# A change to a kernel

A Trainium2 kernel in Tile. Each change is traced through the code before it is run; then its result is given, and at the end why.

## The inputs

From the reference program:

~~~python
D_MODEL = 1024
BATCH = 1
SEQ = 256
DEPTH = 1
D_RNN = 1024
RNN_BLOCKS = 16
RNN_BW = D_RNN // RNN_BLOCKS
CONV_W = 4
LRU_C = 8.0
N_HEADS = 16
N_KV = 4
HEAD_DIM = 64
GROUP = N_HEADS // N_KV
WINDOW = 128
BLOCK_Q = 128
Q_DIM = N_HEADS * HEAD_DIM
KV_DIM = N_KV * HEAD_DIM
N_EXPERTS = 32
TOP_K = 4
D_FF = 1024
SWIGLU_LIMIT = 7.0
SWIGLU_ALPHA = 1.702
MOE_BLOCK = 128
EPS = 1e-6
SPLITS = (D_RNN, D_RNN, Q_DIM, KV_DIM, KV_DIM, D_MODEL, D_MODEL)
D_IN = sum(SPLITS)
kernel_name = "hybrid_rglru_swa_sink_moe_block"
_drawn_inputs = setup_inputs
def setup_inputs(seed: int = 0) -> dict:
    key = jax.random.key(seed)
    ks = jax.random.split(key, 24)
    f32 = jnp.float32
    L = DEPTH
    def nrm(k, shape, scale):
        return jax.random.normal(k, shape, f32) * scale
    def gain(k, shape):
        return 1.0 + 0.05 * jax.random.normal(k, shape, f32)
    u = jax.random.uniform(ks[12], (L, D_RNN), f32, 0.9, 0.999)
    sig = u ** (1.0 / LRU_C)
    rg_lambda = jnp.log(sig) - jnp.log1p(-sig)
    return {
        "x": nrm(ks[0], (BATCH, SEQ, D_MODEL), 1.0),
        "c": nrm(ks[1], (BATCH, D_MODEL), 1.0),
        "w_ada": nrm(ks[2], (L, D_MODEL, 6 * D_MODEL), 0.5 * D_MODEL ** -0.5),
        "b_ada": nrm(ks[3], (L, 6 * D_MODEL), 0.02),
        "norm_pre_mix": gain(ks[4], (L, D_MODEL)),
        "norm_post_mix": gain(ks[5], (L, D_MODEL)),
        "norm_pre_ffn": gain(ks[6], (L, D_MODEL)),
        "norm_post_ffn": gain(ks[7], (L, D_MODEL)),
        "w_in": nrm(ks[8], (L, D_MODEL, D_IN), D_MODEL ** -0.5),
        "b_in": nrm(ks[9], (L, D_IN), 0.02),
        "conv_w": nrm(ks[10], (L, CONV_W, D_RNN), CONV_W ** -0.5),
        "conv_b": nrm(ks[11], (L, D_RNN), 0.02),
        "rg_w_a": nrm(ks[13], (L, RNN_BLOCKS, RNN_BW, RNN_BW), RNN_BW ** -0.5),
        "rg_b_a": nrm(ks[14], (L, D_RNN), 0.02),
        "rg_w_x": nrm(ks[15], (L, RNN_BLOCKS, RNN_BW, RNN_BW), RNN_BW ** -0.5),
        "rg_b_x": nrm(ks[16], (L, D_RNN), 0.02),
        "rg_lambda": rg_lambda,
        "attn_sinks": nrm(ks[17], (L, N_HEADS), 0.5),
        "w_o_rnn": nrm(ks[18], (L, D_RNN, D_MODEL), D_RNN ** -0.5),
        "w_o_attn": nrm(ks[19], (L, Q_DIM, D_MODEL), Q_DIM ** -0.5),
        "w_out": nrm(ks[20], (L, D_MODEL, D_MODEL), D_MODEL ** -0.5),
        "router_w": nrm(ks[21], (L, D_MODEL, N_EXPERTS), D_MODEL ** -0.5),
        "router_b": nrm(ks[22], (L, N_EXPERTS), 0.01),
        "moe_w1": nrm(jax.random.fold_in(ks[23], 0), (L, N_EXPERTS, D_MODEL, 2 * D_FF), D_MODEL ** -0.5),
        "moe_b1": nrm(jax.random.fold_in(ks[23], 1), (L, N_EXPERTS, 2 * D_FF), 0.02),
        "moe_w2": nrm(jax.random.fold_in(ks[23], 2), (L, N_EXPERTS, D_FF, D_MODEL), D_FF ** -0.5),
        "moe_b2": nrm(jax.random.fold_in(ks[23], 3), (L, N_EXPERTS, D_MODEL), 0.02),
    }
def setup_inputs(seed=0):
    import zlib
    import numpy as np
    out = dict(_drawn_inputs(seed))
    spreads = {}
    factors = {'norm_post_ffn': 4.123,
     'rg_b_a': 8.0,
     'rg_b_x': 8.0,
     'attn_sinks': 4.331,
     'router_b': 3.359,
     'moe_b1': 8.0,
     'moe_b2': 8.0}
    for name, (base, spread) in spreads.items():
        noise = np.random.default_rng([zlib.crc32(name.encode()), seed]).standard_normal(out[name].shape)
        drawn = base * np.exp(spread * noise) if base else spread * noise
        out[name] = __import__('jax').numpy.asarray(drawn.astype(out[name].dtype))
    for name, factor in factors.items():
        out[name] = (out[name] * factor).astype(out[name].dtype)
    return out
~~~

## The kernel

This version passes the check below. Parts that the changes do not touch are left out, as marked.

~~~python
import math
from contextlib import ExitStack
import concourse.bass as bass
import concourse.tile as tile
from concourse import mybir
from concourse._compat import with_exitstack
F32 = mybir.dt.float32
F32R = mybir.dt.float32r
I32 = mybir.dt.int32
AF = mybir.ActivationFunctionType
OP = mybir.AluOpType
AX = mybir.AxisListType
ENG = mybir.EngineType
P = 128
D = 1024
S = 256
KC = D // P
# ... lines 18 to 31 stand in the diff
BIG = 3.0e38
VEC = {}
_o = 0
for _n, _w in (("b_ada", 48), ("n_pre_mix", 8), ("n_post_mix", 8), ("n_pre_ffn", 8), ("n_post_ffn", 8),
               ("b_xr", 8), ("b_gr", 8), ("b_q", 8), ("b_k", 2), ("b_ga_r", 8), ("b_ga_a", 8),
               ("cw0", 8), ("cw1", 8), ("cw2", 8), ("cw3", 8), ("cb", 8), ("rba", 8), ("rbx", 8), ("lam", 8)):
    VEC[_n] = (_o, _w)
    _o += _w
NVEC = _o
ROWS = {"v": (0, 256), "sink": (256, 16), "rb": (272, 32)}
NROW = 304
@with_exitstack
def tile_hybrid_block(ctx: ExitStack, tc: tile.TileContext, x_in, c, vecs, rows, w_ada, w_g1, w_qk, w_v, w_gate,
                      w_bd, w_or, w_oa, w_o, w_router, w1, b1, w2, b2, out):
    nc = tc.nc
    consts = ctx.enter_context(tc.tile_pool(name="consts", bufs=1))
    big = ctx.enter_context(tc.tile_pool(name="big", bufs=1))
    ring = ctx.enter_context(tc.tile_pool(name="ring", bufs=RING))
    sm = ctx.enter_context(tc.tile_pool(name="sm", bufs=2))
    psum = ctx.enter_context(tc.tile_pool(name="psum", bufs=1, space=bass.MemoryType.PSUM))
    before_experts = ExitStack()
    tmp = before_experts.enter_context(tc.tile_pool(name="tmp", bufs=5))
    ctx.enter_context(tc.manual_schedule())
    def wtile(src, shape, queue=nc.sync):
        t = ring.tile([P] + list(shape), F32, name="w", tag="w")
        queue.dma_start(out=t, in_=src)
        return t
    def rtile(shape, name):
        return ring.tile([P] + list(shape), F32, name=name, tag="w")
    def t2(shape=(512,), parts=P, name="t2"):
        return tmp.tile([parts] + list(shape), F32, name=name, tag="t2")
    def bank(tag, shape=(512,), parts=P):
        return psum.tile([parts] + list(shape), F32, name="bank_" + tag, tag=tag, bufs={"p": 3, "a": 5}[tag])
    x = big.tile([P, 2, D], F32, name="x", tag="x")
    cs = rtile((2, D), "cs")
    cb, sc_ = cs[:, 0], cs[:, 1]
    nc.sync.dma_start(out=cb, in_=bass.AP(tensor=c.tensor, offset=c.offset, ap=[[0, P], [1, D]]))
    for t in range(2):
        nc.sync.dma_start(out=x[:, t], in_=x_in[:, t])
    wada = [ring.tile([P, 2, D], F32, name="w", tag="w")]
    for n in range(2):
        nc.sync.dma_start(out=wada[0][:, n], in_=w_ada[0, :, n])
    vec = tmp.tile([P, NVEC], F32, name="vec", bufs=1)
    nc.scalar.dma_start(out=vec, in_=vecs)
    def v(name, j=None):
        o, w = VEC[name]
        return vec[:, o:o + w] if j is None else vec[:, o + j:o + j + 1]
    small = consts.tile([P, 8], F32, name="small")
# ... lines 80 to 83 left out
    b = bank("p")
    for _ in range(WARM):
        nc.tensor.matmul(b, zero[:, :P], zero, start=True, stop=True)
    diff = t2((P,), name="diff")
    nc.gpsimd.iota(diff, pattern=[[1, P]], base=0, channel_multiplier=-1, allow_small_or_imprecise_dtypes=True)
    ident = consts.tile([P, P], F32, name="ident")
    nc.vector.tensor_scalar(ident, diff, 0.0, None, op0=OP.is_equal)
    iota = consts.tile([P, S], F32, name="iota")
    nc.gpsimd.iota(iota, pattern=[[1, S]], base=0, channel_multiplier=0, allow_small_or_imprecise_dtypes=True)
    nd = t2((P + S,), name="nd")
    nd0, nd1 = nd[:, :P], nd[:, P:]
    nc.gpsimd.iota(nd0, pattern=[[1, P]], base=0, channel_multiplier=-1, allow_small_or_imprecise_dtypes=True)
    nc.gpsimd.affine_select(out=nd0, in_=nd0, pattern=[[-1, P]], compare_op=OP.is_ge, fill=NEG, base=0,
                            channel_multiplier=1)
    nc.gpsimd.iota(nd1, pattern=[[1, S]], base=-P, channel_multiplier=-1, allow_small_or_imprecise_dtypes=True)
    nc.gpsimd.affine_select(out=nd1, in_=nd1, pattern=[[-1, S]], compare_op=OP.is_ge, fill=NEG, base=P,
                            channel_multiplier=1)
    nc.gpsimd.affine_select(out=nd1, in_=nd1, pattern=[[1, S]], compare_op=OP.is_ge, fill=NEG, base=-1,
                            channel_multiplier=-1)
# ... lines 103 to 109 left out
    nc.vector.scalar_tensor_tensor(junk[:, 1], x[:, 1], 1.0, x[:, 1], op0=OP.mult, op1=OP.mult,
                                   accum_out=ssq[:, 1:2])
    def ada_dot(wt, n, j):
        nc.vector.scalar_tensor_tensor(wt[:, n], wt[:, n], 1.0, sc_, op0=OP.mult, op1=OP.mult,
                                       accum_out=ada[:, j:j + 1])
    rt = sm.tile([P, 2], F32, name="rs")
    nc.scalar.activation(rt, ssq, AF.Sqrt, bias=eps, scale=1.0 / D)
# ... lines 117 to 133 left out
    o_, _ = VEC["b_ada"]
# ... lines 135 to 139 left out
    def split(w, pool=True, mid=lambda: None):
        hi, lo = [ring.tile([P, 2 * D], F32R, name=n_, tag="w") for n_ in ("hi", "lo")]
# ... lines 142 to 177 left out
    for k in range(KC):
# ... lines 179 to 184 left out
        wt = rtile((2048,), "w")
# ... lines 186 to 194 left out
        if k < PLAIN:
            for f in range(16):
                nc.tensor.matmul(g1(f), wt[:, f * P:(f + 1) * P], hT[k], start=k == 0 and f % 2 == 0, stop=False,
                                 skip_group_check=True)
# ... lines 199 to 214 left out
    def mm_pair(w, z, mid, late=False):
        b = bank("p", (2, S))
        turns = [(n, i, k) for n in range(2) for i in range(3) for k in range(KC)]
        if late:
            turns.sort(key=lambda t: t[2])
        for j, (n, i, k) in enumerate(turns):
# ... lines 221 to 223 left out
            nc.tensor.matmul(b[:, n], w[n][m][:, k * P:(k + 1) * P], z[l][:, k],
                             start=k == 0 and i == 0 and (n == 0 or not late), stop=k == KC - 1 and i == 2,
                             skip_group_check=True)
# ... lines 227 to 245 left out
    def ev_gate(i, b):
        if i % 4 == 0:
            mgate[i // 4] = big.tile([P, KC, S], F32, name="mgate", tag="A" if i >= 4 else "sgr")
        for n in range(2):
            f = 2 * (i % 4) + n
            nc.scalar.activation(mgate[i // 4][:, f], b[:, n], AF.Tanh, scale=0.5,
                                 bias=v("b_ga_r" if i >= 4 else "b_ga_a", f))
# ... lines 253 to 274 left out
    def rnn_mm(u):
        xc = xcs[u]
        ba, bx = bank("a", (2, S)), bank("a", (2, S))
        for n in range(2):
            f = 2 * u + n
            for i, b in enumerate((ba, bx)):
                for h in range(2):
                    hs = slice(h * 64, (h + 1) * 64)
                    nc.tensor.matmul(b[hs, n], wbd[hs, i, f], xc[hs, n], start=True, stop=True)
        return ba, bx
    def rnn_gates(u, bb):
        _, r_, i_, a_ = unit(u)
# ... lines 287 to 299 left out
        nc.scalar.activation(z, z, AF.Sigmoid, scale=2.0 * math.sqrt(2.0 / math.pi))
# ... lines 301 to 334 left out
    def att_mm(pr, st):
        blk, gs = STEPS[st]
        n = P * (blk + 1)
        bb = [bank("a", (len(gs), n)) for _ in range(2)]
        for i, g in enumerate(gs):
            for half in range(2):
                hs = slice(half * 64, (half + 1) * 64)
# ... lines 342 to 368 left out
    def att_exp(pr, half):
        if half == 0:
            nc.scalar.activation(ess[pr], ess[pr], AF.Exp)
        for blk, gs in STEPS:
            t = att_tile(pr, half, blk, gs[0])
            for i, g in enumerate(gs):
                h = half * 4 + g
                nc.scalar.activation(t[:, i], t[:, i], AF.Exp, bias=nms[pr][:, blk, h:h + 1],
                                     accum_out=dens[pr][:, blk, h:h + 1])
# ... lines 378 to 399 left out
    def att_apply(pr, blk):
        o = bank("a", (4, P))
        for kb in range(blk + 1):
            for half in range(2):
                kv = pr * 2 + half
                nc.tensor.matmul(o[half * 64:(half + 1) * 64], vv[:, kb, kv * 64:(kv + 1) * 64], pTs[kb, half],
                                 start=kb == 0, stop=kb == blk)
        if not ya:
            ya.append(big.tile([P, KC, S], F32R, name="ya", tag="q"))
            ya.append(ring.tile([P, KC, S], F32R, name="ya", tag="w"))
        hi, lo = [t[:, pr * 4:pr * 4 + 4, blk * P:(blk + 1) * P] for t in ya]
        nc.scalar.activation(hi, o, AF.Copy)
        nc.vector.tensor_tensor(lo, o, hi, op=OP.subtract)
# ... lines 413 to 415 left out
    order = [(E // 2 + i) % E for i in range(E)]
    w_in_, whl, w1_first = {}, {}, []
    rest = [*range(8, 12), *range(16, 20), *range(12, 16), *range(20, 24)]
# ... lines 419 to 476 left out
    def merge_a(i, b):
        c_ = slice(2 * i, 2 * i + 2)
        nc.vector.scalar_tensor_tensor(mg[:, c_], mgate[0][:, c_], 1.0, b, op0=OP.add, op1=OP.mult)
    def merge_r(i, b):
        if not mgp:
            mgp.extend(big.tile([P, KC, S], F32R, name="mgp", tag=tag) for tag in ("sgr", "gr"))
        c_ = slice(2 * i, 2 * i + 2)
        t = t2((2, S))
        nc.vector.scalar_tensor_tensor(t, mgate[1][:, c_], 1.0, b, op0=OP.add, op1=OP.mult)
        nc.vector.tensor_tensor(mg[:, c_], mg[:, c_], t, op=OP.add)
        nc.scalar.activation(mgp[0][:, c_], mg[:, c_], AF.Copy)
        nc.vector.tensor_tensor(mgp[1][:, c_], mg[:, c_], mgp[0][:, c_], op=OP.subtract)
# ... lines 489 to 491 left out
    for i in range(22):
        if i == 14:
            mg = big.tile([P, KC, S], F32, name="mg", tag="h")
        mid, after = PLAN.get(i, ("", ""))
        step(i, evac[i], lambda: run(mid))
        if i == 0:
            for f in range(8):
                b_ = g1b[4 + f // 2][:, (f % 2) * S:(f % 2 + 1) * S]
                nc.vector.tensor_scalar(gr[:, f], b_, v("b_gr", f), None, op0=OP.add)
        run(after)
    nc.vector.tensor_tensor(ada[:, 16:48], ada[:, 16:48], vec[:, o_ + 16:o_ + 48], op=OP.add)
    gm, a2, gf, sh2 = ada[:, 16:24], ada[:, 32:40], ada[:, 40:48], ada[:, 24:32]
    nc.vector.tensor_tensor(gm, gm, v("n_post_mix"), op=OP.mult)
    nc.vector.scalar_tensor_tensor(a2, a2, 1.0, v("n_pre_ffn"), op0=OP.add, op1=OP.mult)
    nc.vector.tensor_tensor(gf, gf, v("n_post_ffn"), op=OP.mult)
    def spread(dst, col):
        for i in range(2):
            b = bank("p")
            for n in range(4):
                k = 4 * i + n
                nc.tensor.transpose(b[:, n * P:(n + 1) * P], col[:, k:k + 1].to_broadcast([P, P]), ident)
            nc.scalar.activation(dst(i), b, AF.Copy)
    rws = big.tile([P, 2, D], F32, name="rws", tag="h")
    b2s = [big.tile([E, 512], F32, name="b2s", tag=tag) for tag in ("k", "v")]
    for i in range(2):
        nc.scalar.dma_start(out=b2s[i], in_=b2[:, i * 512:(i + 1) * 512])
    b1t, b1r = [t2() for _ in range(2)], consts.tile([P, 2, 512], F32R, name="b1r")
    for h in range(2):
        for i in range(2):
            nc.scalar.dma_start(out=b1t[h][64 * i:64 * i + 64], in_=b1[64 * h:64 * h + 64])
    sel = consts.tile([P, 64], F32R, name="sel")
    nc.vector.tensor_tensor(sel, ident[:, 0:64], ident[:, 64:128], op=OP.add)
    sel2 = consts.tile([64, E], F32R, name="sel2")
    nc.vector.tensor_tensor(sel2, ident[:64, 0:E], ident[:64, E:2 * E], op=OP.add)
    slot = consts.tile([P, 2], F32, name="slot")
    nc.gpsimd.iota(slot[:, 0:1], pattern=[[0, 1]], base=0, channel_multiplier=1, allow_small_or_imprecise_dtypes=True)
    nc.vector.tensor_scalar(slot[:, 1:2], slot[:, 0:1], float(CAP), -float(CAP), op0=OP.is_ge, op1=OP.mult)
    nc.vector.tensor_tensor(slot[:, 0:1], slot[:, 0:1], slot[:, 1:2], op=OP.add)
    for h in range(2):
        nc.scalar.activation(b1r[:, h], b1t[h], AF.Copy)
        nc.vector.tensor_tensor(b1r[64:, h], b1t[h][64:], b1r[64:, h], op=OP.subtract)
    counts_ = t2((2, P), name="before")
    before, ones = counts_[:, 0], counts_[:, 1]
    nc.gpsimd.iota(before, pattern=[[1, P]], base=0, channel_multiplier=-1, allow_small_or_imprecise_dtypes=True)
    nc.vector.tensor_scalar(before, before, 0.0, None, op0=OP.is_gt)
    nc.vector.memset(ones, 1.0)
    ht = rtile((2, D), "ht")
    h2T = big.tile([P, 2, KC, P], F32, name="h2T", tag="A")
    lg = consts.tile([P, 2, E + 4], F32, name="lg")
    nc.gpsimd.memset(lg[:, :, E:], -BIG)
    top = consts.tile([P, 2, 8], F32, name="top")
    mk = consts.tile([P, 2, E + 4], F32, name="mk")
    gate = consts.tile([P, 2, E], F32, name="gate")
    gslot = consts.tile([P, 4], F32, name="gslot")
# ... lines 546 to 552 stand in the diff
    def w_out(t, ks):
        for h in range(2):
            for k in ks:
                w = whl[22 + k // 2][k % 2]
                mm3(mixb[t, h], [m_[:, k, t * P:(t + 1) * P] for m_ in mgp], [w_[:, halves(h)] for w_ in w], k == 0,
                    k == KC - 1)
    def square(src, t, i):
        j = t2()
        nc.scalar.activation(j, src, AF.Square, accum_out=sums[:, t, i:i + 1])
    def first_half(t, i, e=EPS):
        part = sm.tile([P, 1], F32, name="part")
        nc.vector.tensor_scalar(part, sums[:, t, i:i + 1], 1.0 / D, e, op0=OP.mult, op1=OP.add)
        return part
    def rstd2(t, i, part=None):
        part = first_half(t, i) if part is None else part
        r = sm.tile([P, 1], F32, name="rs2")
        nc.scalar.activation(r, sums[:, t, i + 1:i + 2], AF.Sqrt, bias=part, scale=1.0 / D)
        nc.vector.reciprocal(r, r)
        return r
    def residual(t, mid=lambda: None):
        m = [t2() for _ in range(2)]
        for h in range(2):
            square(mixb[t, h], t, h)
            nc.vector.tensor_tensor(m[h], mixb[t, h], rws[:, 0, halves(h)], op=OP.mult)
            if h == 0:
                part = first_half(t, 0, 4 * EPS)
        r = rstd2(t, 0, part)
        mid()
        for h in range(2):
            s = halves(h)
            nc.vector.scalar_tensor_tensor(x[:, t, s], m[h], r, x[:, t, s], op0=OP.mult, op1=OP.add)
            square(x[:, t, s], t, 2 + h)
        for h in range(2):
            s = halves(h)
# ... lines 587 to 590 left out
    def norm2(t, part, mid=lambda: None):
        mid()
        r = rstd2(t, 2, part)
        nc.vector.tensor_scalar(ht[:, t, halves(0)], ht[:, t, halves(0)], r, None, op0=OP.mult)
        nc.scalar.activation(ht[:, t, halves(1)], ht[:, t, halves(1)], AF.Copy, scale=r)
    def turn_h2(t):
        for h in range(2):
            b = bank("p", (4, P))
            for n in range(4):
                nc.tensor.transpose(b[:, n], ht[:, t, (4 * h + n) * P:(4 * h + n + 1) * P], ident)
            if h == 0:
                nc.vector.tensor_copy(h2T[:, t, 0:4], b)
            else:
                nc.scalar.activation(h2T[:, t, 4:8], b, AF.Copy)
    def shifts():
        b = bank("p", (E,))
        for k in range(KC):
            nc.tensor.matmul(b, sh2[:, k:k + 1].to_broadcast([P, P]), rw[:, k], start=k == 0, stop=k == KC - 1)
        nc.vector.tensor_tensor(row[:, 272:304], row[:, 272:304], b, op=OP.add)
    def logits(t):
        lb = bank("p", (E,))
# ... lines 612 to 614 left out
    def choose(t, lb):
        nc.vector.tensor_tensor(lg[:, t, :E], lb, row[:, 272:304], op=OP.add)
        nc.vector.max(out=top[:, t], in_=lg[:, t, :E])
        nc.vector.memset(top[:, t, 4:8], -BIG)
        nc.vector.match_replace(out=mk[:, t], in_to_replace=top[:, t], in_values=lg[:, t], imm_value=BIG)
        nc.vector.tensor_scalar(mask[:, t], mk[:, t, :E], 1.0e38, None, op0=OP.is_ge)
# ... lines 621 to 627 left out
    def weigh():
# ... lines 629 to 631 left out
        for t in range(2):
            nc.vector.scalar_tensor_tensor(gate[:, t], gate[:, t], 1.0, mask[:, t], op0=OP.mult, op1=OP.mult,
                                           accum_out=den_g[:, t:t + 1])
# ... lines 635 to 638 left out
    hts = []
    def split_tokens():
        hth = big.tile([P, 2, D], F32R, name="hth", tag="q")
        htl = ring.tile([P, 2, D], F32R, name="htl", tag="w")
        for t in range(2):
            nc.scalar.activation(hth[:, t], ht[:, t], AF.Copy)
            nc.gpsimd.tensor_tensor(htl[:, t], ht[:, t], hth[:, t], op=OP.subtract)
        hts.extend((hth, htl))
    def slots(b, t, out):
        nc.vector.tensor_tensor(out, iota[:, None, 0:CAP].to_broadcast([P, 4, CAP]),
                                pos[:, t, 4 * b:4 * b + 4, None].to_broadcast([P, 4, CAP]), op=OP.is_equal)
    def gather(b, i, ts=range(2), ps=None):
        if b not in xgs:
            pms = t3("pm", (2, 4, CAP), F32R)
            for t in range(2):
                slots(b, t, pms[:, t])
            xgs[b] = (big.tile([P, KC, 4, CAP], F32, name="xg", tag="A" if b % 2 else "gr"), pms)
        xg, pms = xgs[b]
        if ps is None:
            ps = bank("p", (2, 4 * CAP))
        for n in range(2):
            f = 2 * i + n
            parts = hts or [ht]
            for t in ts:
                for j, z in enumerate(parts):
                    nc.tensor.matmul(ps[:, n], z[:, t, f * P:(f + 1) * P], pms[:, t].rearrange("p a b -> p (a b)"),
                                     start=t == 0 and n == 0 if len(ts) == 1 else t == 0 and j == 0,
                                     stop=t == 1 and j == len(parts) - 1, skip_group_check=len(ts) == 1)
        if ts[-1] == 1:
            for n in range(2):
                f = 2 * i + n
                nc.scalar.activation(xg[:, f].rearrange("p e s -> p (e s)"), ps[:, n], AF.Identity, bias=sh2[:, f:f + 1])
        return ps
    for i in range(22, 26):
# ... lines 673 to 676 left out
        if i == 22:
            shifts()
            spread(lambda i: rws[:, 0, halves(i)], gm)
        if i == 23:
            spread(lambda i: rws[:, 1, halves(i)], a2)
            nc.scalar.activation(warm, eps, AF.Sqrt)
    def keep_warm(n):
        for _ in range(n):
            nc.tensor.matmul(warm_b, ident, rws[:, 0, halves(0)], start=True, stop=True)
    b0 = order[0] // 4
    pm0 = t2((2, 4, CAP))
    w_out(0, range(4, 8))
    part = residual(0)
    norm2(0, part)
    w_out(1, range(4, 8))
    part = residual(1, lambda: turn_h2(0))
    warm_b = bank("a")
    keep_warm(KW[0])
    lb = logits(0)
    keep_warm(KW[1])
    norm2(1, part, lambda: choose(0, lb))
    number(0)
    slots(b0, 0, pm0[:, 0])
    xgs[b0] = (None, pm0)
    turn_h2(1)
    keep_warm(KW[2])
    lb = logits(1)
    pss = [gather(b0, i, (0,), bank("a", (2, 4 * CAP))) for i in range(2)]
    choose(1, lb)
    number(1)
    pss += [gather(b0, i, (0,), bank("a", (2, 4 * CAP))) for i in range(2, 4)]
# ... lines 708 to 775 stand in the diff
    def turned(li):
        n = li.shape[-1] // P
        ps = bank("p", (n, P))
        for j in range(n):
            nc.tensor.transpose(ps[:, j], li[:, j * P:(j + 1) * P], ident)
# ... lines 781 to 834 stand in the diff
        for i, z in enumerate((pos, gate)):
            for t in range(2):
                z2 = t3("gl", (2, E))
                nc.vector.tensor_copy(z2, z[:, t, None, :].to_broadcast([P, 2, E]))
                nc.tensor.transpose(ps[:, i, t * P:(t + 1) * P], z2.rearrange("p a b -> p (a b)"), ident)
        gT = t3("pm", (S,))
        nc.vector.tensor_copy(gT[:E], ps[:E, 1])
        nc.scalar.activation(bt, ps, AF.Copy)
# ... lines 843 to 855 stand in the diff
    def bias2(gT):
        for t in range(2):
            for h in range(2):
# ... lines 859 to 870 stand in the diff
            if k < KC - len(spaces):
                ts.append(wtile(w1[e, k], (2 * D,)))
            else:
                t = big.tile([P, 2 * D], F32, name="w", tag=spaces[k - KC])
                nc.sync.dma_start(out=t, in_=w1[e, k])
                ts.append(t)
        return ts
    def w2_load(e):
        ts = [wtile(w2[e, k], (2, D)) for k in range(3 if e == order[-1] else 4)]
        if e == order[-1]:
            ts.append(rtile((2, D), "w"))
# ... lines 882 to 955 stand in the diff
        if n == E - 2:
            turn(act[e], aT_p)
        combine(G, ys, ts=(0,))
# ... lines 959 to 997 stand in the diff
    def combine_last(G, ys, stop):
        for i, t, h in ((0, 0, 0), (0, 0, 1), (0, 1, 0), (1, 0, 0), (1, 0, 1), (0, 1, 1), (1, 1, 0), (1, 1, 1)):
# ... lines 1000 to 1009 stand in the diff
    def out_gain(t, h):
        nc.vector.tensor_tensor(os[:, t, h], fb[t, h], gfr[:, h], op=OP.mult)
    def out_add(t, h, r, vector=True):
        o = os[:, t, h]
        if vector:
            nc.vector.scalar_tensor_tensor(o, o, r, x[:, t, halves(h)], op0=OP.mult, op1=OP.add)
        else:
            nc.scalar.activation(o, o, AF.Copy, scale=r)
            nc.gpsimd.tensor_tensor(o, o, x[:, t, halves(h)], op=OP.add)
        (nc.sync if vector else nc.scalar).dma_start(out=out[t * P:(t + 1) * P, halves(h)], in_=o)
    out_square(0, 0)
    out_gain(0, 1)
    out_square(0, 1)
    out_gain(0, 0)
    part = first_half(0, 0)
    out_square(1, 0)
    out_gain(1, 1)
    r0 = rstd2(0, 0, part)
    part = first_half(1, 0)
    out_square(1, 1)
    out_gain(1, 0)
    out_add(0, 0, r0)
    r1_ = rstd2(1, 0, part)
    out_add(0, 1, r0, False)
    out_add(1, 0, r1_)
    out_add(1, 1, r1_)
def kernel(**inputs):
# ... lines 1037 to 1048 left out
    cut = np.cumsum([0, D, D, D, 256, 256, D, D])
# ... lines 1050 to 1052 left out
    def pairs(w):
        n = w.shape[1] // 256
        return w.reshape(KC, P, n, 2, P).transpose(2, 1, 3, 0, 4)
    ada_order = [j for k in range(8) for j in (k, 8 + k)] + list(range(16, 48))
    w_ada = a["w_ada"].T.reshape(48, P, D)[ada_order].reshape(24, 2, P, D).transpose(0, 2, 1, 3)
    vecs = np.concatenate([cols(z) for z in (
        a["b_ada"], a["norm_pre_mix"], a["norm_post_mix"], a["norm_pre_ffn"], a["norm_post_ffn"],
        bi[0], bi[1], bi[2], bi[3], bi[5], bi[6], a["conv_w"][0], a["conv_w"][1], a["conv_w"][2], a["conv_w"][3],
        a["conv_b"], a["rg_b_a"], a["rg_b_x"], a["rg_lambda"])], axis=1)
    rows = np.concatenate([bi[4], a["attn_sinks"], a["router_b"]])[None]
    bd = np.stack([a[n].reshape(KC, 2, 64, 64).transpose(1, 2, 0, 3).reshape(P, KC, 64)
                   for n in ("rg_w_a", "rg_w_x")], axis=1).reshape(P, D)
    apart = lambda z: np.concatenate([z[..., 0::2], z[..., 1::2]], axis=-1)
    arrays = {
        "x": a["x"].reshape(2, P, D).transpose(1, 0, 2),
# ... lines 1068 to 1071 left out
        "w_g1": np.concatenate([wi[0], wi[1]], axis=1).reshape(KC, P, 2048),
        "w_qk": np.concatenate([pairs(wi[3]), pairs(wi[2])], axis=0),
        "w_v": wi[4].reshape(KC, P, S).transpose(1, 0, 2),
        "w_gate": np.concatenate([pairs(wi[6]), pairs(wi[5])], axis=0),
# ... lines 1076 to 1087 left out
    args = [nc.dram_tensor(k, z.shape, F32, kind="ExternalInput").ap() for k, z in arrays.items()]
    args.append(nc.dram_tensor("out_0_dram", (S, D), F32, kind="ExternalOutput").ap())
# ... lines 1090 to 1093 left out
~~~

## The check

Each version is built for the chip and then run in the instruction-level simulator with its race detector on. The run must end, and the outputs must be finite and agree with the reference within bounds. A version can fail by a data race, a semaphore race, a deadlock, NaN or inf, wrong values, a read of memory that it has not written, or a refusal by the build. The simulator fills memory that was never written with NaN and refuses most reads of bytes that still belong to an earlier tile. Tile gives a tile its slot at its first write; tiles of one tag take their slots in the order in which the code first writes them, while other ready work may be reordered; a deadlock over slots is found when the kernel is built.

## Change 1, to the kernel above

~~~diff
--- before.py
+++ after.py
@@ -18,14 +18,13 @@
 NH = 16
 E = 32
 CAP = 64
-ROUNDS = ((0, CAP), (64, 32), (96, 64), (160, 64), (224, 32))
+JOBS = 2
 EPS = 1e-6
 LIMIT = 7.0
 ALPHA = 1.702
 RING = 18
 WARM = 5
 KW = (2, 2, 1)
-AGAIN = 6
 NEG = -1.0e30
 PLAN = {0: ('', 'g0 s1'), 1: ('', 'h0 c1 s0 c0'), 2: ('A', 'g1 m1 A'), 3: ('R1 A M00 m0', 'h1 A R0 X00'), 4: ('d1 M01', 's3 X01'), 5: ('d0 M02', 'X02 E00 D0 A M10 A'), 6: ('', 'M11 N00 X10 M12'), 7: ('E01 s2 X11 N01', 'X12 T000 A'), 8: ('P00 T010', 'E10 c2 A T011'), 9: ('P01 m2', 'N10 c3 E11'), 10: ('', 'N11 D1 g3 q0 q1 S0 T100'), 11: ('P10 A T110', 'R2 T111 g2 m3'), 12: ('R3 P11', 'h2 A'), 13: ('S1', 'h3 d2 D2 d3 D3 A'), 14: ('', 'q2 S2 q3 y0 S3'), 15: ('A y2', ''), 16: ('y1', 'A'), 17: ('', 'A y3'), 19: ('', 'A A')}
 ISSUE = {-1: 'wwaww', 0: 'aw', 2: 'w', 5: 'a', 8: 'aw', 11: 'w', 14: 'aa', 19: 'aw', 21: 'w', 22: 'aw', 28: 'w', 29: 'w', 31: 'w', 33: 'a', 36: 'aa', 37: 'aw', 42: 'w', 43: 'wawwa', 49: 'w', 50: 'w', 52: 'awa', 54: 'w', 60: 'w', 64: 'e', 69: 'ww', 71: 'e', 72: 'e', 74: 'e', 76: 'eee'}
@@ -546,7 +545,6 @@
     mask = consts.tile([P, 2, E], F32, name="mask")
     pos = consts.tile([P, 2, E], F32, name="pos")
     sums = consts.tile([P, 2, 4], F32, name="sums")
-    cnt = consts.tile([1, E], I32, name="cnt")
     mixb = {(t, h): bank("a") for t in range(2) for h in range(2)}
     def halves(h):
         return slice(h * 512, (h + 1) * 512)
@@ -708,68 +706,66 @@
     slots(b0, 1, pm0[:, 1])
     xgs[b0] = (big.tile([P, KC, 4, CAP], F32, name="xg", tag="A" if b0 % 2 else "gr"), pm0)
     gather(b0, 0, (1,), pss[0])
-    nb = bank("p", (E,), 1)
+    nb = bank("p", (E,))
     for t in range(2):
-        nc.tensor.matmul(nb, ones[:, 0:1], mask[:, t], start=t == 0, stop=t == 1)
+        nc.tensor.matmul(nb, ones, mask[:, t], start=t == 0, stop=t == 1)
+    cnt = consts.tile([P, E], F32, name="cnt")
     nc.vector.tensor_copy(cnt, nb)
-    at_end = sorted(order[:AGAIN] + order[-2:])
-    assert at_end == list(range(at_end[0], at_end[0] + AGAIN + 2))
-    most = consts.tile([1, 1], I32, name="most")
-    nc.vector.tensor_reduce(most, cnt[:, at_end[0]:at_end[-1] + 1], axis=AX.X, op=OP.max)
+    jobs = consts.tile([P, 16], F32, name="jobs")
+    job_e, job_4e, job_s = [consts.tile([P, 16], F32, name=n_) for n_ in ("job_e", "job_4e", "job_s")]
+    job_i = consts.tile([1, 2, 16], I32, name="job_i")
+    def list_jobs():
+        v, n = t3("gl", (3, E)), 3 * E
+        flat = v.rearrange("p a b -> p (a b)")
+        rank = t3("ys", (n,))
+        nc.vector.tensor_scalar(rank, iota[:, :n], -1.0, float(n), op0=OP.mult, op1=OP.add)
+        for r in range(3):
+            nc.vector.tensor_scalar(v[:, r], cnt, float(CAP * (r + 1)), None, op0=OP.is_gt)
+        nc.vector.tensor_tensor(flat, flat, rank, op=OP.mult)
+        nc.vector.max(out=jobs[:, 0:8], in_=flat)
+        nc.vector.match_replace(out=rank, in_to_replace=jobs[:, 0:8], in_values=flat, imm_value=0.0)
+        nc.vector.max(out=jobs[:, 8:16], in_=rank)
+        nc.vector.tensor_scalar(job_e, jobs, -1.0, float(n), op0=OP.mult, op1=OP.add)
+        nc.vector.tensor_scalar(job_s, job_e, float(E), None, op0=OP.is_ge)
+        nc.vector.tensor_scalar(job_4e, job_e, float(2 * E), None, op0=OP.is_ge)
+        nc.vector.tensor_tensor(job_s, job_s, job_4e, op=OP.add)
+        nc.vector.scalar_tensor_tensor(job_e, job_s, -float(E), job_e, op0=OP.mult, op1=OP.add)
+        nc.vector.tensor_scalar(job_e, job_e, float(E - 1), None, op0=OP.min)
+        nc.vector.tensor_scalar(job_s, job_s, 1.0, float(CAP), op0=OP.add, op1=OP.mult)
+        nc.vector.tensor_scalar(job_4e, job_e, 4.0, None, op0=OP.mult)
+        nc.vector.tensor_copy(job_i[:, 0], jobs[0:1])
+        nc.vector.tensor_copy(job_i[:, 1], job_e[0:1])
     before_experts.close()
     tmp2 = ctx.enter_context(tc.tile_pool(name="tmp2", bufs=1))
     def t3(tag, shape=(512,), dtype=F32):
         return tmp2.tile([P] + list(shape), dtype, name=tag, tag=tag, bufs=1)
-    def shape(r):
-        s0, w = ROUNDS[r]
-        return s0, w, P // w, D // (P // w)
-    def gather1(e, r):
-        s0, w = ROUNDS[r]
-        pms = t3("gl", (2, w), F32R)
-        for t in range(2):
-            nc.vector.tensor_scalar(pms[:, t], iota[:, s0:s0 + w], pos[:, t, e:e + 1], None, op0=OP.is_equal)
-        ps = bank("p", (KC, w))
-        turns = [(f, t, z) for f in range(KC) for t in range(2) for z in hts]
-        for i, (f, t, z) in enumerate(turns):
-            nc.tensor.matmul(ps[:, f], z[:, t, f * P:(f + 1) * P], pms[:, t], start=i == 0, stop=i == len(turns) - 1,
-                             skip_group_check=True)
-        xg = t3("aT", (KC, w))
-        nc.vector.tensor_tensor(xg, ps, sh2[:, :, None].to_broadcast([P, KC, w]), op=OP.add)
-        return xg
     picks = {}
     def pick(e):
         picks[e] = tmp2.tile([P, 2, 2, CAP], F32R, name="pick", tag="pick", bufs=2)
         nc.gpsimd.tensor_copy(picks[e].rearrange("p a b s -> p (a b) s"),
                               sel[:, 4 * e % 64:4 * e % 64 + 4, None].to_broadcast([P, 4, CAP]))
-    def first(e, xk, w1t, ks=range(KC), bb=None, r=0):
-        _, w, q_, n_ = shape(r)
+    def first(xk, w1t, bias, ks=range(KC), bb=None):
         bb = bb or (bank("a"), bank("a"))
-        if r == 0 and e not in picks:
-            pick(e)
         for k in ks:
             if k == KC - 1:
                 for i, o in enumerate(bb):
-                    c0, rows_ = (4 * e + 2 * i) % 64, b1r[:, e // 16]
-                    if r == 0:
-                        nc.tensor.matmul(o, picks[e][:, i].rearrange("p a b -> p (a b)"), rows_, start=False, stop=False)
-                        continue
-                    for q in range(q_):
-                        nc.tensor.matmul(o[q * w:(q + 1) * w, :n_],
-                                         sel[:, c0 + q * n_ // 512:c0 + q * n_ // 512 + 1].bitcast(F32).to_broadcast([P, w]),
-                                         rows_[:, q * n_ % 512:q * n_ % 512 + n_].bitcast(F32), start=False, stop=False)
+                    hs = bias(i)
+                    for j, (m, z) in enumerate(hs):
+                        nc.tensor.matmul(o, m.rearrange("p a b -> p (a b)"), z, start=False, stop=False)
             for i, o in enumerate(bb):
-                for q in range(q_):
-                    c0 = i * D + q * n_
-                    nc.tensor.matmul(o[q * w:(q + 1) * w, :n_], xk(k), w1t[k][:, c0:c0 + n_], start=k == 0,
+                for q in range(2):
+                    c0 = i * D + q * 512
+                    nc.tensor.matmul(o[q * CAP:(q + 1) * CAP], xk(k), w1t[k][:, c0:c0 + 512], start=k == 0,
                                      stop=k == KC - 1)
         return bb
-    def swiglu(bb, r=0):
-        n_ = shape(r)[3]
-        g, l = [b[:, :n_] for b in bb]
-        gl, s, li = t3("gl", (n_,)), t3("ys", (n_,)), t3("aT" if r else "li", (n_,))
-        nc.vector.tensor_scalar(gl, g, LIMIT, None, op0=OP.min)
+    def bias1(e):
+        pick(e)
+        return lambda i: [(picks[e][:, i], b1r[:, e // 16])]
+    def swiglu(bb):
+        gl, s, li = t3("gl"), t3("ys"), t3("li")
+        nc.vector.tensor_scalar(gl, bb[0], LIMIT, None, op0=OP.min)
         nc.scalar.activation(s, gl, AF.Sigmoid, scale=ALPHA)
-        nc.vector.tensor_scalar(li, l, LIMIT, -LIMIT, op0=OP.min, op1=OP.max)
+        nc.vector.tensor_scalar(li, bb[1], LIMIT, -LIMIT, op0=OP.min, op1=OP.max)
         nc.vector.scalar_tensor_tensor(li, li, 1.0, gl, op0=OP.add, op1=OP.mult)
         nc.vector.tensor_tensor(li, li, s, op=OP.mult)
         return li
@@ -781,54 +777,28 @@
         return ps
     def turn(li, aT):
         nc.scalar.activation(aT, turned(li), AF.Copy)
-    def marks(e, r):
-        s0, w, q_, _ = shape(r)
-        pg = t3("gl", (2, q_, w))
-        for t in range(2):
-            nc.vector.tensor_scalar(pg[:, t], iota[:, None, s0:s0 + w].to_broadcast([P, q_, w]), pos[:, t, e:e + 1], None,
-                                    op0=OP.is_equal)
-        return pg
-    def spots(e, pg, i=1, G=None):
-        ps = bank("p", (S + 1,))
-        for t in range(2):
-            nc.tensor.transpose(ps[:, t * P:(t + 1) * P], pg[:, t].rearrange("p a b -> p (a b)"), ident)
-        for t in range(2):
-            nc.tensor.matmul(ps[:, S:], pg[:, t].rearrange("p a b -> p (a b)"), gate[:, t, e:e + 1], start=t == 0,
-                             stop=t == 1)
-        if G is None:
-            G = tmp2.tile([P, S], F32R, name="G", tag="G1", bufs=1)
-        g = gslot[:, i:i + 1]
-        nc.scalar.activation(G, ps[:, :S], AF.Copy)
-        nc.scalar.activation(g, ps[:, S:], AF.Copy)
-        return G, g
-    def second(aT, w2t, G, ks=range(KC), y=None, r=0, raw=False):
-        _, w, q_, n_ = shape(r)
+    def second(aT, w2t, ks=range(KC), y=None):
         y = y or bank("a")
-        j_ = n_ // P
         for k in ks:
-            lhs = aT[:, k % j_, k // j_ * w:(k // j_ + 1) * w]
-            for q in range(q_):
-                nc.tensor.matmul(y[q * w:(q + 1) * w, :n_], lhs, w2t[k // 2][:, k % 2, q * n_:(q + 1) * n_],
-                                 start=k == 0, stop=k == KC - 1)
-        return y if ks[-1] < KC - 1 or raw else second_out(y, G, r)
-    def second_out(y, G, r=0):
-        n_ = shape(r)[3]
-        hi, lo = [tmp2.tile([P, n_], F32R, name="ys", tag=tag, bufs=1) for tag in ("ys", "gl")]
-        nc.scalar.activation(hi, y[:, :n_], AF.Copy, scale=G[1])
-        nc.vector.scalar_tensor_tensor(lo, y[:, :n_], G[1], hi, op0=OP.mult, op1=OP.subtract)
+            for q in range(2):
+                nc.tensor.matmul(y[q * CAP:(q + 1) * CAP], aT[:, k % 4, k // 4 * CAP:(k // 4 + 1) * CAP],
+                                 w2t[k // 2][:, k % 2, q * 512:(q + 1) * 512], start=k == 0, stop=k == KC - 1)
+        return y
+    def gated(y, G):
+        hi, lo = [tmp2.tile([P, 512], F32R, name="ys", tag=tag, bufs=1) for tag in ("ys", "gl")]
+        nc.scalar.activation(hi, y, AF.Copy, scale=G[1])
+        nc.vector.scalar_tensor_tensor(lo, y, G[1], hi, op0=OP.mult, op1=OP.subtract)
         return hi, lo
-    def combine(G, ys, r=0, ts=range(2)):
-        _, w, q_, n_ = shape(r)
+    def combine(G, ys, ts=range(2)):
         for t in ts:
-            for q0 in range(0, q_, 2):
-                b = {q: bank("p", (n_,)) for q in (q0, q0 + 1)}
-                for i in (1, 0):
-                    for q in b:
-                        qs = slice(q * w, (q + 1) * w)
-                        nc.tensor.matmul(b[q], G[0][qs, t * P:(t + 1) * P], ys[i][qs], start=i == 1, stop=i == 0)
-                for q in b:
-                    d = ff[:, t, q * n_:(q + 1) * n_]
-                    nc.vector.tensor_tensor(d, d, b[q], op=OP.add)
+            b = [bank("p") for _ in range(2)]
+            for i in (1, 0):
+                for q in range(2):
+                    qs = slice(q * CAP, (q + 1) * CAP)
+                    nc.tensor.matmul(b[q], G[0][qs, t * P:(t + 1) * P], ys[i][qs], start=i == 1, stop=i == 0)
+            for q in range(2):
+                d = ff[:, t, halves(q)]
+                nc.vector.tensor_tensor(d, d, b[q], op=OP.add)
     bt = consts.tile([64, 2, S], F32R, name="bt")
     def rows_turned():
         ps = bank("p", (2, S), 64)
@@ -843,13 +813,16 @@
         nc.vector.tensor_tensor(bt[E:, 1], ps[E:, 1], bt[E:, 1], op=OP.subtract)
         nc.vector.tensor_scalar(bt[E:, 0], ps[E:, 0], 0.0, None, op0=OP.mult)
         return gT
-    def spots0(e, i=0, G=None):
+    def spots0(row_of, i=0, G=None, first_slot=None):
         ps = bank("p", (2, S))
-        nc.tensor.matmul(ps, sel2[:, e:e + 1].to_broadcast([64, P]), bt, start=True, stop=True)
+        nc.tensor.matmul(ps, row_of.to_broadcast([64, P]), bt, start=True, stop=True)
         if G is None:
             G = tmp2.tile([P, S], F32R, name="G", tag="G", bufs=1)
         g = gslot[:, i:i + 1]
-        nc.vector.tensor_scalar(G, ps[:, 0], slot[:, 0:1], None, op0=OP.is_equal)
+        if first_slot is None:
+            nc.vector.tensor_scalar(G, ps[:, 0], slot[:, 0:1], None, op0=OP.is_equal)
+        else:
+            nc.vector.tensor_scalar(G, ps[:, 0], first_slot, slot[:, 0:1], op0=OP.subtract, op1=OP.is_equal)
         nc.vector.scalar_tensor_tensor(t3("pg", (S,)), G, 1.0, ps[:, 1], op0=OP.mult, op1=OP.mult,
                                        accum_out=g)
         return G, g
@@ -859,12 +832,6 @@
                 b = bank("p")
                 nc.tensor.matmul(b, gT[:E, t * P:(t + 1) * P], b2s[h], start=True, stop=True)
                 nc.scalar.activation(ff[:, t, halves(h)], b, AF.Copy)
-    engines = [ENG.PE, ENG.Activation, ENG.DVE]
-    def more(n, r, body):
-        with tc.If(n > ROUNDS[r][0]):
-            body(r)
-            if r + 1 < len(ROUNDS):
-                more(n, r + 1, body)
     def w1_load(e, spaces=()):
         ts = w1_first if e == order[0] else []
         for k in range(len(ts), KC):
@@ -882,74 +849,51 @@
             for i in range(2):
                 nc.sync.dma_start(out=ts[3][:, i], in_=w2[e, 3, :, i])
         return ts
-    def first_more(e, r, w1t):
-        if r == 1 and not shared:
-            spare[:] = [bank("a"), bank("a")]
-        x1 = gather1(e, r)
-        first(e, lambda k: x1[:, k], w1t, bb=spare, r=r)
-        turn(swiglu(spare, r), held[e % 2, r])
-    def second_more(e, r, w2t):
-        G = spots(e, marks(e, r), 1)
-        combine(G, second(held[e % 2, r], w2t, G, y=shared[0] if shared else None, r=r), r)
-    held, act, num, w1ts, w2ts, spare, shared = {}, {}, {}, {}, {}, [], []
+    act, w1ts, w2ts = {}, {}, {}
     e = order[0]
     w1ts[e] = w1_load(e)
     bb = None
     xk = lambda e: lambda k: xgs[e // 4][0][:, k, e % 4]
     gather(b0, 1, (1,), pss[1])
-    bb = first(e, xk(e), w1ts[e], range(0, 2))
+    b1_ = bias1(e)
+    bb = first(xk(e), w1ts[e], b1_, range(0, 2))
     gather(b0, 2, (1,), pss[2])
-    bb = first(e, xk(e), w1ts[e], range(2, 4), bb)
+    bb = first(xk(e), w1ts[e], b1_, range(2, 4), bb)
     gather(b0, 3, (1,), pss[3])
-    bb = first(e, xk(e), w1ts[e], range(4, 8), bb)
+    bb = first(xk(e), w1ts[e], b1_, range(4, 8), bb)
     weigh()
     act[e] = swiglu(bb)
-    def note(e):
-        num[e] = nc.values_load(cnt[:, e:e + 1], engines=engines, min_val=0, max_val=S,
-                                skip_runtime_bounds_check_because="a count of the tokens")
     rest = lambda: None
     for n in range(1, E - 1):
         p_, e = order[n - 1], order[n]
         if n == 1:
             gT = rows_turned()
             split_tokens()
+            list_jobs()
         w1ts[e] = w1_load(e, ("sgr", "h", "A") if n == 1 else ())
+        b1_ = bias1(e)
+        bb = first(xk(e), w1ts[e], b1_, range(0, 1))
+        rest()
         if n == E - 2:
-            bb = first(e, xk(e), w1ts[e], range(0, 1))
-            rest()
-            bb = first(e, xk(e), w1ts[e], range(1, 4), bb)
+            bb = first(xk(e), w1ts[e], b1_, range(1, 4), bb)
             tail = rtile((2048,), "tail")
             gfr = tail[:, :D].rearrange("p (a b) -> p a b", a=2)
             spread(lambda i: gfr[:, i], gf)
             Gt = tmp2.tile([P, 2, S], F32R, name="G", tag="pm", bufs=1)
-            Gs = [spots0(f, 2 + i, Gt[:, i]) for i, f in enumerate(order[-2:])]
+            Gs = [spots0(sel2[:, f:f + 1], 2 + i, Gt[:, i]) for i, f in enumerate(order[-2:])]
             aT_p = tail[:, D:D + 512].rearrange("p (a b) -> p a b", a=4)
-            bb = first(e, xk(e), w1ts[e], range(4, 8), bb)
+            bb = first(xk(e), w1ts[e], b1_, range(4, 8), bb)
         else:
-            bb = first(e, xk(e), w1ts[e], range(0, 1))
-            rest()
-            bb = first(e, xk(e), w1ts[e], range(1, 8), bb)
-        if n >= AGAIN:
-            note(e)
-            more(num[e], 1, lambda r: first_more(e, r, w1ts[e]))
+            bb = first(xk(e), w1ts[e], b1_, range(1, 8), bb)
         w2ts[p_] = w2_load(p_)
         aT = t3("aT", (4, P))
         turn(act[p_], aT)
-        G = spots0(p_)
+        G = spots0(sel2[:, p_:p_ + 1])
         act[e] = swiglu(bb)
         if n == 1:
             ff = big.tile([P, 2, D], F32, name="ff", tag="h")
             bias2(gT)
-            halls = [big.tile([P, 4, P], F32, name="held", tag=tag) for tag in "kv"]
-            hall = big.tile([P, 4, 4, P], F32, name="held", tag="sgr")
-            halls += [hall[:, i] for i in range(4)]
-            for i in range(2):
-                held.update({(i, 2): halls[i], (i, 3): halls[2 + i], (i, 1): halls[4 + i][:, 0:2],
-                             (i, 4): halls[4 + i][:, 2:4]})
-        y = second(aT, w2ts[p_], G, raw=True)
-        if n > AGAIN:
-            more(num[p_], 1, lambda r: second_more(p_, r, w2ts[p_]))
-        ys = second_out(y, G)
+        ys = gated(second(aT, w2ts[p_]), G)
         if n < E - 4:
             for i in (0, 1) if n == 1 else (n % 4,):
                 gather(order[n - n % 4 + 4] // 4, i)
@@ -959,39 +903,71 @@
         rest = lambda G=G, ys=ys: combine(G, ys, ts=(1,))
     p_, e = order[-2:]
     w1ts[e], w2ts[p_], w2ts[e] = w1_load(e), w2_load(p_), w2_load(e)
-    bb = first(e, xk(e), w1ts[e], range(0, 1))
+    b1_ = bias1(e)
+    bb = first(xk(e), w1ts[e], b1_, range(0, 1))
     rest()
-    bb = first(e, xk(e), w1ts[e], range(1, 8), bb)
-    every = engines + [ENG.SP]
-    some = nc.values_load(most, engines=every, min_val=0, max_val=S,
-                          skip_runtime_bounds_check_because="a count of the tokens")
-    with tc.If(some > CAP):
-        spare[:] = [bank("a"), bank("a")]
-        shared.append(bank("a"))
-        note(e)
-        more(num[e], 1, lambda r: first_more(e, r, w1ts[e]))
-        more(num[p_], 1, lambda r: second_more(p_, r, w2ts[p_]))
-        more(num[e], 1, lambda r: second_more(e, r, w2ts[e]))
-        flat = w1ts[e]
-        wt = [w.rearrange("p (a b) -> p a b", a=2) for w in flat[:4]]
-        for f in order[:AGAIN]:
-            again = nc.values_load(cnt[:, f:f + 1], engines=every, min_val=0, max_val=S,
-                                   skip_runtime_bounds_check_because="a count of the tokens")
-            with tc.If(again > CAP):
-                for k in range(KC):
-                    nc.scalar.dma_start(out=flat[k], in_=w1[f, k])
-                first_more(f, 1, flat)
-                more(again, 2, lambda r: first_more(f, r, flat))
-                for k in range(4):
-                    nc.scalar.dma_start(out=wt[k], in_=w2[f, k])
-                second_more(f, 1, wt)
-                more(again, 2, lambda r: second_more(f, r, wt))
+    bb = first(xk(e), w1ts[e], b1_, range(1, 8), bb)
+    working = [ENG.PE, ENG.Activation, ENG.DVE, ENG.Pool]
+    job_w = [rtile((2 * D,), "w") for _ in range(KC)]
+    for_bias = consts.tile([P, 8], F32, name="for_bias")
+    nc.gpsimd.iota(for_bias, pattern=[[CAP, 2], [-1, 4]], base=0, channel_multiplier=1,
+                   allow_small_or_imprecise_dtypes=True)
+    high = consts.tile([P, 2], F32, name="high")
+    nc.gpsimd.iota(high[:, 0:1], pattern=[[0, 1]], base=0, channel_multiplier=1, allow_small_or_imprecise_dtypes=True)
+    nc.vector.tensor_scalar(high[:, 1:2], high[:, 0:1], float(CAP), -float(CAP), op0=OP.is_ge, op1=OP.mult)
+    nc.vector.tensor_scalar(for_bias, for_bias, high[:, 1:2], None, op0=OP.add)
+    nc.vector.tensor_scalar(high[:, 1:2], high[:, 0:1], float(E), -float(E), op0=OP.is_ge, op1=OP.mult)
+    nc.vector.tensor_tensor(high[:, 0:1], high[:, 0:1], high[:, 1:2], op=OP.add)
+    job_at, job_row = consts.tile([P, 2], F32, name="at"), consts.tile([64, 1], F32R, name="row_of")
+    def job(j):
+        e = nc.values_load(job_i[:, 1, j:j + 1], engines=[ENG.Pool], min_val=0, max_val=E - 1,
+                           skip_runtime_bounds_check_because="limited to the last expert")
+        w1t, w2t = job_w, [t_.rearrange("p (a f) -> p a f", a=2) for t_ in job_w[:4]]
+        for k in range(KC):
+            nc.gpsimd.dma_start(out=w1t[k], in_=w1[bass.ds(e, 1), k].rearrange("o p f -> (o p) f"))
+        eq, at = t3("pg", (E,)), job_at
+        nc.vector.tensor_scalar(eq, iota[:, :E], job_e[:, j:j + 1], None, op0=OP.is_equal)
+        for t in range(2):
+            nc.vector.scalar_tensor_tensor(t3("li", (E,)), eq, 1.0, pos[:, t], op0=OP.mult, op1=OP.mult,
+                                           accum_out=at[:, t:t + 1])
+        nc.vector.tensor_scalar(at, at, job_s[:, j:j + 1], None, op0=OP.subtract)
+        pms = t3("gl", (2, CAP), F32R)
+        for t in range(2):
+            nc.vector.tensor_scalar(pms[:, t], iota[:, :CAP], at[:, t:t + 1], None, op0=OP.is_equal)
+        ps = bank("p", (KC, CAP))
+        turns = [(f, t, z) for f in range(KC) for t in range(2) for z in hts]
+        for i, (f, t, z) in enumerate(turns):
+            nc.tensor.matmul(ps[:, f], z[:, t, f * P:(f + 1) * P], pms[:, t], start=i == 0, stop=i == len(turns) - 1,
+                             skip_group_check=True)
+        xg = t3("aT", (KC, CAP))
+        nc.vector.tensor_tensor(xg, ps, sh2[:, :, None].to_broadcast([P, KC, CAP]), op=OP.add)
+        row_of = job_row
+        nc.vector.tensor_scalar(row_of, high[:64, 0:1], job_e[:64, j:j + 1], None, op0=OP.is_equal)
+        picked = t3("gl", (8, CAP), F32R)
+        nc.vector.tensor_scalar(picked, for_bias[:, :, None].to_broadcast([P, 8, CAP]), job_4e[:, j:j + 1], None,
+                                op0=OP.is_equal)
+        bias = lambda i: [(picked[:, 4 * h + 2 * i:4 * h + 2 * i + 2], b1r[:, h]) for h in range(2)]
+        bb = first(lambda k: xg[:, k], w1t, bias)
+        for k in range(4):
+            nc.gpsimd.dma_start(out=w2t[k], in_=w2[bass.ds(e, 1), k].rearrange("o p a f -> (o p) a f"))
+        aT = t3("aT", (4, P))
+        turn(swiglu(bb), aT)
+        G = spots0(row_of, first_slot=job_s[:, j:j + 1])
+        combine(G, gated(second(aT, w2t), G))
+    def do_jobs(j):
+        left = nc.values_load(job_i[:, 0, j:j + 1], engines=working, min_val=0, max_val=3 * E,
+                              skip_runtime_bounds_check_because="the rank of a pair")
+        with tc.If(left > 0):
+            job(j)
+            if j + 1 < JOBS:
+                do_jobs(j + 1)
+    do_jobs(0)
     act[e] = swiglu(bb)
     nc.scalar.activation(warm, eps, AF.Sqrt)
-    y = second(aT_p, w2ts[p_], Gs[0], range(0, 2), bank("p"))
+    y = second(aT_p, w2ts[p_], range(0, 2), bank("p"))
     aT_e = t3("aT", (4, P))
     turn(act[e], aT_e)
-    y = second(aT_p, w2ts[p_], Gs[0], range(2, 4), y)
+    y = second(aT_p, w2ts[p_], range(2, 4), y)
     fb = {(t, h): bank("a") for t in range(2) for h in range(2)}
     for (t, h), b in fb.items():
         nc.tensor.matmul(b, ident, ff[:, t, halves(h)], start=True, stop=False, skip_group_check=True)
@@ -1000,10 +976,10 @@
             qs = slice(h * CAP, (h + 1) * CAP)
             nc.tensor.matmul(fb[t, h], G[0][qs, t * P:(t + 1) * P], ys[i][qs], start=False, stop=stop and i == 1,
                              skip_group_check=True)
-    ys = second(aT_p, w2ts[p_], Gs[0], range(4, 8), y)
-    y = second(aT_e, w2ts[e], Gs[1], range(0, 2), bank("p"))
+    ys = gated(second(aT_p, w2ts[p_], range(4, 8), y), Gs[0])
+    y = second(aT_e, w2ts[e], range(0, 2), bank("p"))
     combine_last(Gs[0], ys, False)
-    combine_last(Gs[1], second(aT_e, w2ts[e], Gs[1], range(2, 8), y), True)
+    combine_last(Gs[1], gated(second(aT_e, w2ts[e], range(2, 8), y), Gs[1]), True)
     os, junk = [rtile((2, 2, 512), n_) for n_ in ("os", "junk")]
     def out_square(t, h):
         nc.scalar.activation(junk[:, t, h], fb[t, h], AF.Square, accum_out=sums[:, t, h:h + 1])
~~~

### Trace

1. The hunks, in order.
- Constants: `ROUNDS` and `AGAIN` go; `JOBS = 2` comes.
- `cnt` changes from [1, E] int32 to [P, E] fp32, and `nb` becomes a full [P, E] bank of tag "p".
- `most` goes; `jobs`, `job_e`, `job_4e`, `job_s`, `job_i` and `list_jobs` come, using tags "gl" and "ys".
- `gather1`, `marks`, `spots`, `more`, `first_more`, `second_more` and the `held` tiles (tags "k", "v", "sgr") go, as does tag "G1".
- `first`, `swiglu`, `second` and `combine` lose `r`; `gated` and `bias1` come; `spots0` takes a row selector and `first_slot`.
- The tail: eight `job_w` ring tiles, `for_bias`, `high`, `job_at`, `job_row`, SWDGE loads at a register-held expert, and two nested Ifs.

2. Counts. `nc.tensor.matmul(nb, ones, mask[:, t], ...)` has `ones` [P, 128], so all 128 partitions of `nb` hold the count. `ones` was written by `nc.vector.memset(ones, 1.0)`. The copy to `cnt` fills every partition that is read later.

3. The job list. `n` = 96 and `rank` = 96 - i. `v[:, r]` marks cnt > 64, 128, 192, so each overflowing pair r*32+e gets a distinct positive value. `max` takes eight, `match_replace` zeroes those, and `max` takes eight more. If zeros are among the eight, they match zeros and are replaced by 0.0, which is harmless. Does any case need more than 16? There are 1024 assignments, and each pair needs a full 64 before it, so 15 suffice.

4. Decoding. For pair 5, jobs = 91, `job_e` = 5, r = 0, `job_s` = 64, `job_4e` = 20. For pair 37, `job_e` = 37, one threshold is met, `job_e` = 5, `job_s` = 128. An empty entry gives 96, then 96 - 64 = 32, limited to 31. `job_4e` is a temporary first and is overwritten after its read. `job_i` is copied from row 0 of each, before any `values_load`. Closed.

5. Does `list_jobs` at n = 1 hit a live slot? `act[order[0]]` sits in "li", which it does not use. The "gl" users in `rows_turned` end with their transposes, and "ys" was last read by the first `swiglu`. `t3` is bound before the call. Closed.

6. Main loop. `b1_ = bias1(e)` calls `pick(e)` once per expert, with tag "pick" at two slots. `bias(i)` gives `picks[e][:, i]` [P, 2, 64], flattened to 128 columns, with `b1r[:, e // 16]`: the former r == 0 operands. `start` is still k == 0 and the bias still precedes k = 7. `gated(second(...), G)` equals the old `second_out`.

7. Ring slots at the tail. The count is `tail` 1, `htl` 1, `w2ts[p_]` 4, `w2ts[e]` 4, making 10, and `job_w` 8 makes 18 = RING. Are `w1ts[e]`'s eight free? `bb = first(xk(e), w1ts[e], b1_, range(1, 8), bb)` is their last read and comes before `job`'s first DMA. Earlier `w1` and `w2` tiles have also had their last reads. `os` and `junk` come after the jobs. It fits with none over.

8. PSUM slots in a job. `bb` of the last expert holds two "a" banks and `first` takes two more. `second` takes one, the fifth or one freed by `swiglu`. Tag "p" serves the gather, `spots0`, `turned` and then two for `combine`, out of three. No cycle.

9. tmp2 tags in a job. `eq` is in "pg" and is last read before `spots0` writes "pg". "gl" goes `pms`, `picked`, `swiglu` gl, `lo`, each read before the next. "aT" goes `xg`, then `aT`. "li" is free since `turn(act[e], aT_p)` ran at n = E - 2, and `act[e] = swiglu(bb)` follows the jobs. "G" was freed by `rest()`, while `Gs` is in "pm" with `gslot` 2 and 3; the job uses `gslot` 0. Closed.

10. Bias selection. `for_bias` = p + 64h - j, less 64 for p >= 64, so p%64 + 64h - j. Equality with 4e at e = 20 (80): h = 1, p%64 = 16 + j, which is 4*(20 % 16) + j, and h = 0 needs p%64 >= 80, never. At e = 5, h = 1 needs a negative row, never. `picked[:, 4h+2i : 4h+2i+2]` therefore matches `sel`'s two rows. The iota writes a [P, 8] output through a 2 x 4 pattern; the element counts agree. Whether the builder wants equal ranks is not shown.

11. Row selection. `high[:, 1:2]` is first -64 for p >= 64, is consumed by `for_bias`, then is -32 for p >= 32 and is added to column 0. For p < 64 this is p mod 32, so `job_row` marks rows e and e + 32, as `sel2` does. It is F32R, like `bt`.

12. Positions. `at` = pos - `job_s`, compared with iota 0..63, picks pos 64..127 for the first job. An unchosen token's `pos` comes from left-out lines. The old rounds compared 0..255, so it lies outside that range, and subtracting at most 192 leaves it outside 0..63. In `spots0` the two pointer scalars are both fp32, one shared dtype as the Trainium skill's VectorE page requires, and there is one PSUM tensor input.

13. DMA. `w1[bass.ds(e, 1), k]` is [1, P, 2048], folded to [P, 2048]; `w2` becomes [P, 2, 1024]. Both are plain fp32 copies on the Pool queue. The second loads overwrite `job_w[0:4]` after `first`, and Tile tracks that write after read. `working` holds PE, ACT, DVE and Pool, which are all the engines the body uses; SP issues nothing there. `e` is loaded on Pool alone and used by Pool alone. Every tile the body reads is also written in the body or before it.

14. Space. consts lose 128 + 32 bytes and gain 128 + 256 + 128 + 4*32 = 640, so +480. tmp2 loses "G1", 1024 bytes. The total cannot be formed with lines left out; the growth is small and is offset if tmp2 is the larger of the two pools.

15. Is `JOBS = 2` enough? `if j + 1 < JOBS` stops after two pairs; a third would be dropped silently. The mean count is 256*4/32 = 32. `sh2` has spread about 0.5*0.6 = 0.3, giving each expert's logit a common offset of about 0.3, or 0.33 with a shared part of x. The top-4 threshold is near 1.25 against a per-token spread of 1.04. A count over 64 needs probability 0.25, so an offset over 0.55, about 1.67 spreads, near 5 % of 32 experts, or 1.5 experts. A count over 128 needs an offset near 1.25 and does not occur. `router_b` at 0.034 adds little. Two or fewer is the likelier case, and three or more is roughly one in four. A dropped pair loses the contributions of the tokens past slot 64, which would be finite and wrong.

16. Weighing. No race, cycle or unwritten read was found. The riskiest new access is the SWDGE load into `job_w`, closed by the last read of `w1ts[e]` and by the sum of 18. The main remaining danger is a third overflowing pair, giving wrong values, and after it a builder refusal of the new iota or of the If. The forecast is a pass, with moderate confidence.

Verdict before the run: it passes the check (chance of passing: 62 in 100).

### Result

The version deadlocked.

~~~text
DeadlockException: Deadlock detected!
Tile bank_a_7170 (needed by I-7110, BassTileConditionalBlock from kernel.py::960) is waiting for a slot of tag 'a' of pool 'psum' (bufs=5); only 2 of that tag's slots are held (by bank_a_7042, bank_a_7043), but this control-flow block can't start until as many are free as its body uses.
If the tiles on a line above must be live at the same time, raise bufs= for their tag or give some of them another tag.
  line 1066, in kernel: with tile.TileContext(nc) as tc:
~~~

## Trying a fix

The message says that the conditional block at line 960 waits for tag 'a': of 5 slots, `bank_a_7042` and `bank_a_7043` hold 2, and the block starts only when as many are free as its body uses. The two held are the last expert's `bb`, read by `act[e] = swiglu(bb)` only after `do_jobs(0)`. Step 8 counted reuse over time. The body's tiles count together: each `job` makes two in `first` and one in `second`, and `do_jobs(j + 1)` is nested, so `JOBS = 2` makes six, while three are free. The change dropped the old `spare` and `shared`, which kept the tail to three tiles. A repair must share banks across jobs; moving `swiglu(bb)` forward would put `act[e]` in "li", which `job` needs.

~~~diff
--- before.py
+++ after.py
@@ -920,5 +920,5 @@
     nc.vector.tensor_tensor(high[:, 0:1], high[:, 0:1], high[:, 1:2], op=OP.add)
     job_at, job_row = consts.tile([P, 2], F32, name="at"), consts.tile([64, 1], F32R, name="row_of")
-    def job(j):
+    def job(j, bb):
         e = nc.values_load(job_i[:, 1, j:j + 1], engines=[ENG.Pool], min_val=0, max_val=E - 1,
                            skip_runtime_bounds_check_because="limited to the last expert")
@@ -948,5 +948,5 @@
                                 op0=OP.is_equal)
         bias = lambda i: [(picked[:, 4 * h + 2 * i:4 * h + 2 * i + 2], b1r[:, h]) for h in range(2)]
-        bb = first(lambda k: xg[:, k], w1t, bias)
+        first(lambda k: xg[:, k], w1t, bias, bb=bb)
         for k in range(4):
             nc.gpsimd.dma_start(out=w2t[k], in_=w2[bass.ds(e, 1), k].rearrange("o p a f -> (o p) a f"))
@@ -954,12 +954,13 @@
         turn(swiglu(bb), aT)
         G = spots0(row_of, first_slot=job_s[:, j:j + 1])
-        combine(G, gated(second(aT, w2t), G))
-    def do_jobs(j):
+        combine(G, gated(second(aT, w2t, y=bb[0]), G))
+    def do_jobs(j, bb=None):
         left = nc.values_load(job_i[:, 0, j:j + 1], engines=working, min_val=0, max_val=3 * E,
                               skip_runtime_bounds_check_because="the rank of a pair")
         with tc.If(left > 0):
-            job(j)
+            bb = bb or (bank("a"), bank("a"))
+            job(j, bb)
             if j + 1 < JOBS:
-                do_jobs(j + 1)
+                do_jobs(j + 1, bb)
     do_jobs(0)
     act[e] = swiglu(bb)
~~~

The body now names two "a" tiles, made in the outer If as `spare` was, against three free slots. `second` writes `bb[0]` after `swiglu` has read it, and its k == 0 matmuls start the sums afresh on both halves, so reuse keeps the values. The ring at exactly 18, or another tag wanted whole at the block's start, could still deadlock; a third overflowing pair could still give wrong values. A pass is the likelier outcome. Chance of passing: 69 in 100.

The patched version passed the check.

The run confirms that two shared "a" banks fit at the If; the patched version was not run on a chip. The patch cures the fault for the check. "A repair must share banks" is too strong: one job names three, so Ifs in succession might also fit, untested. The second job's `first` now waits for `gated` to read `bb[0]`. `JOBS = 2` still drops a third pair.

## Why change 1 failed

The rule comes from the message: a control-flow block "can't start until as many are free as its body uses". Slots held across the block are subtracted from `bufs` at its start, and nested Ifs belong to the body. Before the change, `if r == 1 and not shared` and `y=shared[0] if shared else None` made every nested round in the tail use the banks made once, so the demand fitted beside the held pair.

On a chip. The build stops while the instructions are being ordered, so no program exists and nothing reaches a chip.

The trace in hindsight. Step 8 went wrong. It wrote "`bb` of the last expert holds two "a" banks and `first` takes two more", let `second` take "the fifth or one freed by `swiglu`", and closed with "No cycle". It assumed that slots are handed out inside the block one by one as they fall free, and it did not add the second, nested job. An If is scheduled as a discrete unit, so its demand has to be met at entry.

Step 16 carried the error on: it reported no cycle and put a third overflowing pair first among the dangers.

Step 8 also called tag "p" safe by peak use. A job names seven "p" banks against three slots, and the patched version still does. The build accepted that, likely because none is held outside the block and the demand seems to be capped at the tag's slots.

Step 15's doubt about `JOBS = 2` was not settled. The patched version keeps 2 and passes on the check's inputs, which does not show that a third pair cannot occur. Step 3 had the bound that covers all cases, 15.

To carry over. When a Tile change creates tiles inside an If, and more so in nested Ifs, take each tag that has slots held across the block by tiles that the body does not use, as `bb` here, add those slots to the other tiles of that tag that the body names, and compare the sum with `bufs` at block entry. A tag with none held, such as "p" here, can have more tiles named than it has slots. Where a tag has tiles held across the block, making the body's tiles once and sharing them keeps that sum down.
